# A change to a kernel

A Trainium2 kernel in raw Bass. Each change is traced through the code before it is run; then its result is given, and at the end why.

## The inputs

From the reference program:

~~~python
D_MODEL = 1024
BATCH = 1
SEQ = 256
DEPTH = 2
N_MEM = 256
EPS = 1e-6
ROPE_THETA = 10000.0
ATT_HEADS = 8
ATT_KV_HEADS = 2
ATT_HEAD_DIM = D_MODEL // ATT_HEADS
IDX_HEADS = 4
IDX_DIM = 64
TOPK_MAX = 256
Q_BLOCK = 128
GDN_HEADS = 8
GDN_DK = 128
GDN_DV = 128
CONV_K = 4
CHUNK = 64
XATT_HEADS = 4
XATT_HEAD_DIM = D_MODEL // XATT_HEADS
FF_DIM = -(-8 * D_MODEL // (3 * 256)) * 256
A_Q = ATT_HEADS * ATT_HEAD_DIM
A_KV = ATT_KV_HEADS * ATT_HEAD_DIM
I_Q = IDX_HEADS * IDX_DIM
I_K = IDX_DIM
I_W = IDX_HEADS
B_QK = GDN_HEADS * GDN_DK
B_V = GDN_HEADS * GDN_DV
B_QKV = 2 * B_QK + B_V
B_A = GDN_HEADS
B_B = GDN_HEADS
G_A = A_Q
G_B = B_V
IN_SPLITS = (A_Q, A_KV, A_KV, I_Q, I_K, I_W, B_QKV, B_A, B_B, G_A, G_B)
IN_COLS = A_Q + 2 * A_KV + I_Q + I_K + I_W + B_QKV + B_A + B_B + G_A + G_B
kernel_name = "hybrid_dsa_gdn_parallel_block"
_drawn_inputs = setup_inputs
def setup_inputs(seed: int = 0) -> dict:
    key = jax.random.key(seed)
    ks = jax.random.split(key, 24)
    f32 = jnp.float32
    def dense(k, shape, fan_in):
        return jax.random.normal(k, shape, f32) * (fan_in ** -0.5)
    def gain(k):
        return 1.0 + 0.02 * jax.random.normal(k, (DEPTH, D_MODEL), f32)
    x = jax.random.normal(ks[0], (BATCH, SEQ, D_MODEL), f32)
    mem = jax.random.normal(ks[1], (BATCH, N_MEM, D_MODEL), f32)
    offsets = jax.random.randint(ks[2], (BATCH, 1), 0, 1024, dtype=jnp.int32)
    positions = offsets + jnp.arange(SEQ, dtype=jnp.int32)[None, :]
    dt = jnp.exp(jax.random.uniform(ks[6], (DEPTH, GDN_HEADS), f32,
                                    jnp.log(0.001), jnp.log(0.1)))
    return {
        "x": x,
        "mem": mem,
        "positions": positions,
        "norm_mix_pre": gain(ks[3]),
        "w_in": dense(ks[4], (DEPTH, D_MODEL, IN_COLS), D_MODEL),
        "conv_w": 0.5 * jax.random.normal(ks[5], (DEPTH, CONV_K, B_QKV), f32),
        "a_log": jnp.log(jax.random.uniform(ks[7], (DEPTH, GDN_HEADS), f32, 1.0, 16.0)),
        "dt_bias": dt + jnp.log(-jnp.expm1(-dt)),
        "gdn_norm": 1.0 + 0.02 * jax.random.normal(ks[8], (DEPTH, GDN_DV), f32),
        "w_out": dense(ks[9], (DEPTH, A_Q, D_MODEL), A_Q),
        "norm_mix_post": gain(ks[10]),
        "norm_x_pre": gain(ks[11]),
        "norm_mem": gain(ks[12]),
        "w_xq": dense(ks[13], (DEPTH, D_MODEL, D_MODEL), D_MODEL),
        "w_xkv": dense(ks[14], (DEPTH, D_MODEL, 2 * D_MODEL), D_MODEL),
        "w_xo": dense(ks[15], (DEPTH, D_MODEL, D_MODEL), D_MODEL),
        "norm_x_post": gain(ks[16]),
        "norm_ffn_pre": gain(ks[17]),
        "w_gu": dense(ks[18], (DEPTH, D_MODEL, 2 * FF_DIM), D_MODEL),
        "w_down": dense(ks[19], (DEPTH, FF_DIM, D_MODEL), FF_DIM),
        "norm_ffn_post": gain(ks[20]),
    }
def setup_inputs(seed=0):
    import zlib
    import numpy as np
    out = dict(_drawn_inputs(seed))
    spreads = {}
    factors = {'norm_x_pre': 3.009, 'norm_x_post': 2.948, 'norm_ffn_post': 3.622}
    for name, (base, spread) in spreads.items():
        noise = np.random.default_rng([zlib.crc32(name.encode()), seed]).standard_normal(out[name].shape)
        drawn = base * np.exp(spread * noise) if base else spread * noise
        out[name] = __import__('jax').numpy.asarray(drawn.astype(out[name].dtype))
    for name, factor in factors.items():
        out[name] = (out[name] * factor).astype(out[name].dtype)
    return out
~~~

## The kernel

This version passes the check below. Parts that the changes do not touch are left out, as marked.

~~~python
from contextlib import ExitStack
import numpy as np
import concourse.bass as bass
from concourse import mybir
ALU = mybir.AluOpType
ACT = mybir.ActivationFunctionType
AX_X = mybir.AxisListType.X
F32 = mybir.dt.float32
F32R = mybir.dt.float32r
BF16 = mybir.dt.bfloat16
I32 = mybir.dt.int32
P = 128
D = 1024
KT = D // P
S = 256
# ... lines 16 to 32 left out
COL = dict(zip(SIZES, np.cumsum([0] + list(SIZES.values())[:-1]).tolist()))
HALF = KT * P
FF_SLOTS = FF // 256
TOKENWISE = IDX_HEADS + 2 * G_HEADS
both = lambda part, *which: [(part, i, b) for i in which for b in range(2)]
# ... lines 38 to 49 left out
TOTAL = DEPTH * HALVES
HALF_AT = {key: n for n, key in enumerate(STREAM)}
BLOCK = 32
BLOCKS = P // BLOCK
MATS = TILES * G_HEADS
SOLVERS = MATS * BLOCKS
C_IDENT = 0
# ... lines 57 to 64 stand in the diff
TWO_PI_1 = 6.28125
TWO_PI_2 = 2029.0 / 2 ** 20
TWO_PI_3 = 2 * PI - TWO_PI_1 - TWO_PI_2
PI_BELOW = 3.1415925
TABLE_STEPS = 14
WARM_START = 16
WARM_NORM = (12, 2)
# ... lines 72 to 77 left out
        self.after = {}
        self.layer = 0
class Steps:
    def __init__(self, plan, sem, name):
        self.plan, self.sem, self.name, self.count = plan, sem, name, 0
    def mark(self, what):
        self.count += 1
        self.plan.marks[self.name, self.plan.layer, what] = self.count
        return 1
    def at(self, layer, what):
        return self.sem, self.plan.marks.get((self.name, layer, what), 1)
def program(nc, plan, x_in, mem_in, pos_in, weights, params, pre_gains, post_gains, consts, consts_b, m_dram, t_dram, out):
    with ExitStack() as ctx:
# ... lines 91 to 112 left out
        const_t = sb("const", N_CONST)
# ... lines 114 to 140 left out
        psum = ctx.enter_context(nc.psum_tensor("psum", [P, 8, 512], F32))
# ... lines 142 to 147 left out
        y_parts = feat(y_high_t), feat(y_low_t)
        ox = feat(ox_high_t), feat(ox_low_t)
        ff = tuple(ff_t[:, n:n + 3 * 512].rearrange("p (r k t) -> p r k t", r=3, k=2) for n in (0, 3 * 512))
        vx = vx_t[:, :].rearrange("p (c d) -> p c d", c=TILES)
        rope = rope_t[:, :].rearrange("p (w t) -> p w t", w=4)
        ident = const_t[:, C_IDENT:C_IDENT + P]
        after = const_t[:, C_AFTER:C_AFTER + P]
# ... lines 155 to 161 stand in the diff
        decay_bias = constb_t[:, P:5 * P]
        gates = gates_t[:, :].rearrange("p (k t) -> p k t", t=S)
        conv = conv_t[:, :].rearrange("p (k t) -> p k t", t=S)
        th = th_t[:, :].rearrange("p (b n) -> p b n", b=2)
        sq = sq_t[:, :].rearrange("p (b n) -> p b n", b=2)
        grp = lambda t: t[:, 0:2048].rearrange("p (g h n) -> p g h n", g=4, h=4)
        decay, attn, m_up = grp(decay_t), grp(attn_t), grp(m_t)
# ... lines 169 to 176 left out
        t_up = grp(ra_t)
        q = gates_t[:, 0:2048].rearrange("p (h t) -> p h t", h=HEADS)
        pt0 = rb_t[:, :].rearrange("p (h t) -> p h t", h=HEADS)
        t_low = grp(rb_t)
        p0 = y_t[:, 0:1024].rearrange("p (h s) -> p h s", h=HEADS)
        pt1 = rc_t[:, :].rearrange("p (h t) -> p h t", h=HEADS)
        prod = rc_t[:, :].rearrange("p (g h n) -> p g h n", g=4, h=4)
        g_after = vx_t[:, :].rearrange("p (c h n) -> p c h n", c=TILES, h=G_HEADS)
        rhs = grp(vx_t)
        m_block = vx_t[0:SOLVERS, 1024:2048].rearrange("p (j i) -> p j i", j=BLOCK)
        t_block = sq_t[0:SOLVERS, :].rearrange("p (j i) -> p j i", j=BLOCK)
        t_block_low = sq_t[SOLVERS:2 * SOLVERS, :].rearrange("p (i j) -> p i j", i=BLOCK)
        t_psum = psum[0:SOLVERS, 5:7, :].rearrange("p b (j i) -> p (b j) i", i=BLOCK)
        t_diagonal = psum[0:SOLVERS, 5:7, :].rearrange("p b n -> p (b n)")[:, 0::BLOCK + 1]
# ... lines 191 to 209 left out
        ss2a, more = tiny(2), tiny(2)
# ... lines 211 to 213 left out
        two = lambda: tiny(16).rearrange("p (c h) -> p c h", c=TILES)
# ... lines 215 to 243 left out
        pe_gdn = steps("pe_gdn")
# ... lines 245 to 251 left out
        act_gdn = steps("act_gdn")
# ... lines 253 to 259 left out
        dve_gdn = steps("dve_gdn")
# ... lines 261 to 270 left out
        def bank(what):
            return psum[:, plan.banks.get((plan.layer, what), 0), :]
        angles = y_t[:, 2 * S:6 * S].rearrange("p (w t) -> p w t", w=4)
        def tap(k, block):
            col = R_CONV + 24 * k + block
            return param_t[:, col:col + 1]
        def mem_turned(k):
            return psum[:, 4 + k // 2, (k % 2) * S:(k % 2 + 1) * S]
        def junk(c):
            return (sq_t, th_t)[c][:, :]
        def y_tile(c):
            return psum[:, 4 + 2 * c:6 + 2 * c, :].rearrange("p b n -> p (b n)")
        def cols(ap, n):
            m = ap.shape[-1]
# ... lines 285 to 292 stand in the diff
                if n >= HIGHS:
                    act.wait_ge(slots.sem, n - HIGHS + 1)
                nc.scalar.activation(high[:, n % HIGHS, :], raw[:, n % RAWS, :], ACT.Copy).then_inc(high_ready, 1)
                done[0] = n + 1
        def lows(eng, done, upto, mine):
            for n in range(done[0], min(upto, TOTAL)):
                k = n % RAWS
                if mine(n):
                    eng.wait_ge(high_ready, n + 1)
                    eng.tensor_tensor(low[:, k, :], raw[:, k, :], high[:, n % HIGHS, :].bitcast(F32), ALU.subtract).then_inc(low_ready[k], 1)
# ... lines 303 to 310 left out
        def blocks_of(t, b):
            return t[b * BLOCK:(b + 1) * BLOCK, :].rearrange("p (m n) -> p m n", m=MATS)[:, :, b * BLOCK:(b + 1) * BLOCK]
        def blocks_in(dram, b):
            return bass.AP(dram.tensor, b * MATS * BLOCK * BLOCK, [[BLOCK, BLOCK], [BLOCK * BLOCK, MATS], [1, BLOCK]])
        def ahead(what, extra):
            return plan.after.get((plan.layer, what), 0) + extra
        block = ctx.enter_context(nc.Block())
        @block.sync
        def _(sp):
# ... lines 320 to 326 left out
            sp.dma_start(const_t[:, N_FIRST:], consts[:, N_FIRST:]).then_inc(masks_loaded, 16)
# ... lines 328 to 331 left out
            for c in range(TILES):
                for half in range(2):
                    part = slice(512 * half, 512 * half + 512)
# ... lines 335 to 338 left out
        def _(pe):
# ... lines 340 to 343 left out
            for c in range(TILES):
                pe.wait_ge(mem_dve, c + 1)
                for k in range(KT):
                    tr = pe.transpose(mem_turned(k)[:, c * P:(c + 1) * P], mem_block(kx_t)[:, c, k * P:(k + 1) * P], ident)
                    if c == 1 and k % 2 == 1:
                        tr.then_inc(mem_pe, 1)
            for layer in range(DEPTH):
# ... lines 351 to 354 left out
                def mark(done, what):
                    plan.after[layer, what] = used[0]
                    return done.mark(what)
                def claim(what, reader, banks=range(7)):
                    b = min(banks, key=lambda b: ((b - turn[0]) % 8))
                    turn[0] = (b + 1) % 8
                    if b in last:
                        pe.wait_ge(*last[b][0].at(layer, last[b][1]))
                    last[b] = reader
                    plan.banks[layer, what] = b
                    return psum[:, b, :]
# ... lines 366 to 384 left out
                def wide(key, act, reader, banks=range(7), waits={}):
                    o = claim(key, reader, banks)
                    for b in range(2):
                        mm = wide_half(o[:, b * S:(b + 1) * S], HALF_AT[key + (b,)], act, {} if b else waits)
                        mm.then_inc(slots.sem, mark(slots, key if b else (key, "first")))
# ... lines 390 to 392 left out
                def tall(part, i, act, outs, halves=range(2)):
                    for b in halves:
# ... lines 395 to 402 left out
                        mm.then_inc(slots.sem, mark(slots, (part, i) if b else ((part, i), "first")))
                def tall_end(part, i, act, outs):
                    w = []
                    for c in range(TILES):
                        for b in range(2):
# ... lines 408 to 413 left out
                            if c == 1:
                                mm.then_inc(slots.sem, mark(slots, (part, i) if b else ((part, i), "first")))
# ... lines 416 to 421 left out
                def norm_transposes(which):
                    for c in range(TILES):
                        if which == "ffn":
                            keep_busy(WARM_NORM[c], 1)
                        for half in range(2):
# ... lines 427 to 431 left out
                            for k in range(4):
                                b = 4 * half + k
                                tr = pe.transpose(o[:, k * P:(k + 1) * P], xn[:, c, b * P:(b + 1) * P], ident)
                            tr.then_inc(pe_t.sem, mark(pe_t, what))
# ... lines 436 to 446 left out
                for c in range(TILES):
                    tr = pe.transpose(o[:, c * TOKENWISE:(c + 1) * TOKENWISE], small_feat[:, c * P:(c + 1) * P], ident[0:TOKENWISE, 0:TOKENWISE])
                tr.then_inc(pe_t.sem, mark(pe_t, "small_tok"))
                o = claim(("v", 0), (act_copy, "v"))
                for b in range(2):
# ... lines 452 to 458 left out
                    mm.then_inc(slots.sem, mark(slots, ("v", 0) if b else ("v", "first")))
# ... lines 460 to 480 left out
                def gram(kind, g, other, banks):
# ... lines 482 to 488 left out
                    mm.then_inc(pe_gdn.sem, mark(pe_gdn, what))
                pe.wait_ge(masks_loaded, 32)
                for c in range(TILES):
                    pe.wait_ge(*dve_gate.at(layer, ("g_after", c)))
                    for hh in range(2):
# ... lines 494 to 499 left out
                        mm.then_inc(pe_gdn.sem, mark(pe_gdn, what))
                pe.matmul(misc[:, 32:40], after, g_tok[:, 0, :], start=True, stop=True)
                pe.matmul(misc[:, 40:48], upto, g_tok[:, 1, :], start=True, stop=True)\
                    .then_inc(pe_gdn.sem, mark(pe_gdn, "g_sums"))
                def squares(j):
# ... lines 505 to 511 left out
                    mm.then_inc(pe_gdn.sem, mark(pe_gdn, ("squares", j)))
# ... lines 513 to 528 left out
                pe.wait_ge(*act_gdn.at(layer, "e_cum"))
# ... lines 530 to 532 left out
                def softmax_transposes():
                    for j in range(HEADS // 2):
                        what = ("pt0", j)
                        o = claim(what, (act_att, what), (j,))
                        pe.wait_ge(*act_att.at(layer, ("p", 0, j // 2)))
                        pe.wait_ge(*act_att.at(layer, ("p", 1, j)))
                        for i in range(2):
                            pe.transpose(o[:, i * S:i * S + P], p0[:, 2 * j + i, :], ident)
                            tr = pe.transpose(o[:, i * S + P:(i + 1) * S], p1[:, 2 * j + i, 0:P], ident)
                        tr.then_inc(pe_att.sem, mark(pe_att, what))
                    for j in range(HEADS // 4):
                        what = ("pt1", j)
                        o = claim(what, (act_att, what), (j,))
                        for i in range(4):
                            tr = pe.transpose(o[:, i * P:(i + 1) * P], p1[:, 4 * j + i, P:S], ident)
                        tr.then_inc(pe_att.sem, mark(pe_att, what))
# ... lines 549 to 557 left out
                hold("t_block", (5, 6), (act_gdn, "t_block"))
# ... lines 559 to 563 left out
                def attended():
                    pe.wait_ge(*act_att.at(layer, ("pt1", 1)))
                    pe.wait_ge(*act_copy.at(layer, "v"))
                    for j in range(HEADS // 2):
                        what = ("att", j)
                        grp_kv = 2 * j // (HEADS // KV_HEADS)
                        o = claim(what, (dve_att, what), beside)
# ... lines 571 to 576 left out
                for g in range(4):
# ... lines 578 to 582 left out
                    o = claim(what, (dve_gdn, what), beside)
                    if g == 0:
                        pe.wait_ge(*dve_conv.at(layer, ("silu", 11)))
                    for i in range(4):
                        tr = pe.transpose(o[:, i * P:(i + 1) * P], conv[:, 16 + 4 * hh + i, c * P:(c + 1) * P], ident)
                    tr.then_inc(pe_gdn.sem, mark(pe_gdn, what))
                for hh in range(2):
                    what = ("k_tok", hh)
                    o = claim(what, (dve_gdn, what), beside)
                    for i in range(4):
# ... lines 593 to 630 stand in the diff
                for g in range(4):
                    what = ("t_up", 64, g)
                    o = claim(what, (act_gdn, what))
                    pe.wait_ge(*dve_gdn.at(layer, ("t_low", 64, g)))
                    for i in range(4):
                        tr = pe.transpose(o[0:64, i * 64:(i + 1) * 64], t_low[64:P, g, i, 0:64], ident[64:P, 64:P])
                    tr.then_inc(pe_gdn.sem, mark(pe_gdn, what))
                def solve(g):
                    what = ("solved", g)
                    o = claim(what, (dve_gdn, ("v_new", g)), range(4))
                    pe.wait_ge(*act_gdn.at(layer, ("t_up", 64, g)))
                    pe.wait_ge(*dve_gdn.at(layer, ("v_tok" if g < 2 else "rhs", g)))
                    for i in range(4):
                        mm = pe.matmul(o[:, i * P:(i + 1) * P], t_up[:, g, i, :], rhs[:, g, i, :], start=True, stop=True)
                    mm.then_inc(pe_gdn.sem, mark(pe_gdn, what))
                def read_out(g):
                    what = ("o", g)
                    o = claim(what, (dve_gdn, ("o_norm", g)), (4 + g,))
                    for i in range(4):
                        mm = pe.matmul(o[:, i * P:(i + 1) * P], attn[:, g, i, :], v_new[:, g, i, :], start=True, stop=True)
                    mm.then_inc(pe_gdn.sem, mark(pe_gdn, what))
                for g in range(2):
                    solve(g)
                for g in range(2):
                    what = ("state", g)
                    o = claim(what, (act_gdn, what), range(4))
# ... lines 657 to 660 left out
                    mm.then_inc(pe_gdn.sem, mark(pe_gdn, what))
                for g in range(2):
                    what = ("ks", g)
                    o = claim(what, (dve_gdn, what), range(4))
                    pe.wait_ge(*act_gdn.at(layer, ("state", g)))
# ... lines 666 to 668 left out
                    mm.then_inc(pe_gdn.sem, mark(pe_gdn, what))
                for g in range(2):
                    read_out(g)
                for g in range(2):
                    what = ("qs", g)
                    o = claim(what, (dve_gdn, what), range(4))
# ... lines 675 to 677 left out
                    mm.then_inc(pe_gdn.sem, mark(pe_gdn, what))
# ... lines 679 to 686 left out
                for j in range(G_HEADS // 2):
                    what = ("yb", j)
                    o = claim(what, (dve_part, ("y_low", j)), ((4, 6, 5, 7)[j],))
# ... lines 690 to 692 left out
                    for i in range(2):
                        hd = 2 * j + i
                        for c in range(TILES):
                            tr = pe.transpose(o[:, i * S + c * P:i * S + (c + 1) * P], o_tok[:, 2 * c + hd // 4, hd % 4, :], ident)
                    tr.then_inc(pe_gdn.sem, mark(pe_gdn, what))
# ... lines 698 to 728 left out
                def cross_transposes(hd):
# ... lines 730 to 732 left out
                    for b in range(2):
                        for c in range(TILES):
                            tr = pe.transpose(o[:, b * S + c * P:b * S + (c + 1) * P], px[:, c, hd, b * P:(b + 1) * P], ident)
                    tr.then_inc(pe_x.sem, mark(pe_x, what))
# ... lines 737 to 775 left out
                def down(i):
                    pe.wait_ge(*dve_part.at(layer, ("ff_low", i)))
                    for k in range(2):
# ... lines 779 to 783 left out
                        mm.then_inc(slots.sem, mark(slots, ("down", i) if k else (("down", i), "first")))
                def down_end(i):
                    pe.wait_ge(*dve_part.at(layer, ("ff_low", i)))
                    w = []
                    for c in range(TILES):
                        for half in range(2):
                            for k in range(2):
# ... lines 791 to 794 left out
                                if c == 1 and half == 1:
                                    mm.then_inc(slots.sem, mark(slots, ("down", i) if k else (("down", i), "first")))
                            if (c, half) != (1, 1):
                                mm.then_inc(pe_out.sem, mark(pe_out, ("down", c, half)))
                def first_gate():
# ... lines 800 to 810 left out
                    mm.then_inc(slots.sem, mark(slots, (("gate", 0), "first")))
# ... lines 812 to 824 left out
        def _(act):
            act.dma_start(const_t[:, 0:N_FIRST], consts[:, 0:N_FIRST]).then_inc(consts_loaded, 16)
# ... lines 827 to 846 left out
            for layer in range(DEPTH):
# ... lines 848 to 910 left out
                def copy(out, src, producer, what, done, name, **kw):
                    high_parts(ahead(what, 3))
                    act.wait_ge(*producer.at(layer, what))
                    nc.scalar.activation(out, src, ACT.Copy, **kw).then_inc(done.sem, done.mark(name))
# ... lines 915 to 918 left out
                if layer == 0:
                    for j in range(4):
                        act.wait_ge(mem_low_ready, 2 * j + 2)
                        nc.scalar.activation(flat(mem_feat[:, 2 * j:2 * j + 2, :]), psum[:, 4 + j, :], ACT.Copy).then_inc(mem_act, 1)
# ... lines 923 to 937 left out
                nc.scalar.activation(beta, small[:, :, 12:20], ACT.Tanh, scale=0.5).then_inc(act_gdn.sem, act_gdn.mark("beta"))
                nc.scalar.activation(a_exp, param_t[:, R_ALOG:R_ALOG + 8], ACT.Exp).then_inc(act_gdn.sem, act_gdn.mark("a"))
                act.wait_ge(*dve_gate.at(layer, "abs"))
                nc.scalar.activation(ga_e, ga_abs, ACT.Exp, scale=-1.0).then_inc(act_gdn.sem, act_gdn.mark("e"))
                act.wait_ge(*dve_gate.at(layer, "w"))
                nc.scalar.activation(ga_ln, ga_w, ACT.Ln).then_inc(act_gdn.sem, act_gdn.mark("ln"))
# ... lines 944 to 955 left out
                for c in range(TILES):
                    for hh in range(2):
                        what = ("decay", c, hh)
                        high_parts(ahead(what, 3))
                        act.wait_ge(*pe_gdn.at(layer, what))
                        nc.scalar.activation(flat(decay[:, 2 * c + hh, :, :]), bank(what), ACT.Exp).then_inc(act_gdn.sem, act_gdn.mark(what))
                act.wait_ge(*pe_gdn.at(layer, "g_sums"))
                nc.scalar.activation(e_last, psum[:, 7, 32:40], ACT.Exp).then_inc(act_gdn.sem, act_gdn.mark("e_last"))
                nc.scalar.activation(e_cum, psum[:, 7, 40:48], ACT.Exp).then_inc(act_gdn.sem, act_gdn.mark("e_cum"))
# ... lines 965 to 977 left out
                def conv_square(j):
                    act.wait_ge(*dve_conv.at(layer, ("silu", j)))
                    if j >= 2:
                        act.wait_ge(*pe_gdn.at(layer, ("squares", j - 2)))
# ... lines 982 to 1023 left out
                for j in range(HEADS // 2):
                    copy(flat(pt0[:, 2 * j:2 * j + 2, :]), bank(("pt0", j)), pe_att, ("pt0", j), act_att, ("pt0", j))
                high_parts(ahead(("bv", 2), 3))
                for j in range(HEADS // 4):
                    copy(flat(pt1[:, 4 * j:4 * j + 4, :]), bank(("pt1", j)), pe_att, ("pt1", j), act_att, ("pt1", j))
                for b in range(BLOCKS):
# ... lines 1030 to 1032 left out
                act.wait_ge(m_stored, 16 * BLOCKS * (layer + 1))
                act.wait_ge(*pe_gdn.at(layer, ("decay", 1, 1)))
                act.dma_start(vx_t[0:SOLVERS, 1024:2048], m_dram).then_inc(m_gathered, 16)
                def gate(part, i, block0):
                    high_parts(ahead((part, i), 3))
                    act.wait_ge(*slots.at(layer, (part, i)))
                    nc.scalar.activation(flat(gates[:, block0 + 2 * i:block0 + 2 * i + 2, :]), bank((part, i)), ACT.Tanh, scale=0.5)\
# ... lines 1040 to 1042 left out
                for i in range(4):
                    gate("gb", i, 8)
                    if i == 0:
                        act.wait_ge(*dve_gdn.at(layer, "t_block"))
                        nc.scalar.activation(t_block_low, t_psum.rearrange("p j i -> p i j"), ACT.Copy).then_inc(act_gdn.sem, act_gdn.mark("t_block_low"))
                        high_parts(ahead(("gb", 1), 1))
                        act.wait_ge(*act_gdn.at(layer, "t_block_low"))
                        act.dma_start(t_dram[SOLVERS:2 * SOLVERS, :], sq_t[SOLVERS:2 * SOLVERS, :]).then_inc(low_stored, 16)
                        nc.scalar.activation(t_block, t_psum, ACT.Copy).then_inc(act_gdn.sem, act_gdn.mark("t_block"))
                        act.wait_ge(*act_gdn.at(layer, "t_block"))
                        act.dma_start(t_dram[0:SOLVERS, :], sq_t[0:SOLVERS, :]).then_inc(up_stored, 16)
                    if i == 1:
                        act.wait_ge(low_stored, 16 * (layer + 1))
                        act.wait_ge(zeros_ready, 2 * (layer + 1))
                        for b in range(BLOCKS):
                            act.dma_start(blocks_of(rb_t, b), blocks_in(t_dram, BLOCKS + b)).then_inc(low_loaded, 16)
                    if i == 2:
# ... lines 1060 to 1067 stand in the diff
                         pe_gdn, ("t_up", 64, g), act_gdn, ("t_up", 64, g))
                mem_highs(1)
                load_gain(0)
                for g in range(2):
                    copy(flat(state[:, 4 * g:4 * g + 4, :]), bank(("state", g)), pe_gdn, ("state", g), act_gdn, ("state", g))
                for g in range(4):
                    high_parts(ahead(("o", g), 3))
# ... lines 1075 to 1077 left out
                    else:
                        act.wait_ge(*pe_gdn.at(layer, ("o", g)))
                        act.wait_ge(*dve_gdn.at(layer, ("rhs", 2 + g)))
                    nc.scalar.activation(th[:, g % 2, :], bank(("o", g)), ACT.Square).then_inc(act_gdn.sem, act_gdn.mark(("o_sq", g)))
                keys_half_out(1)
                keys_out(3)
                for j in range(G_HEADS // 2):
                    act.wait_ge(*dve_gdn.at(layer, ("y", j)))
                    nc.scalar.activation(flat(y_parts[0][:, 2 * j:2 * j + 2, :]), bank(("yb", j)), ACT.Copy)\
# ... lines 1087 to 1092 left out
                def cross_query(hd):
                    copy(flat(qx[:, 2 * hd:2 * hd + 2, :]), bank(("xq", hd)), slots, ("xq", hd), act_copy, ("xq", hd), scale=-X_DH ** -0.5)
# ... lines 1095 to 1101 left out
                def cross_transposed(hd):
                    copy(pxt[:, :, hd, :], bank(("xpt", hd)).rearrange("p (b t) -> p b t", b=TILES), pe_x, ("xpt", hd), act_att, ("xpt", hd))
                def cross_out(hd):
                    copy(flat(ox[0][:, 2 * hd:2 * hd + 2, :]), bank(("ox", hd)), pe_x, ("ox", hd), act_att, ("ox", hd))
# ... lines 1106 to 1219 left out
        def _(dve):
# ... lines 1221 to 1269 left out
            for layer in range(DEPTH):
# ... lines 1271 to 1274 left out
                def prenorm(which, row, between=None):
                    dve.wait_ge(pre_loaded, 16 * (3 * layer + row + 1))
# ... lines 1277 to 1284 left out
                    for c in range(TILES):
                        for half in range(2):
# ... lines 1287 to 1290 left out
                            V.tensor_tensor(h[1][:, to[0], to[1]], bank(what).rearrange("p (k t) -> p k t", k=4),
                                            h[0][:, to[0], to[1]].bitcast(F32), ALU.subtract).then_inc(dve_part.sem, dve_part.mark(("h_low", which, c, half)))
                def postnorm(part, product, row, final=False):
# ... lines 1294 to 1298 left out
                    if product != "down":
                        low_parts(ahead((product, 1), 2))
                        dve.wait_ge(gain_loaded, 16 * (3 * layer + row + 1))
# ... lines 1302 to 1304 left out
                    else:
                        low_parts(ahead((product, 0, 0), 1))
                        dve.wait_ge(gain_loaded, 16 * (3 * layer + row + 1))
# ... lines 1308 to 1359 left out
                link(V.tensor_copy(after_psum, after), dve_gate, "after")
# ... lines 1361 to 1364 left out
                dve.wait_ge(*act_gdn.at(layer, "e"))
# ... lines 1366 to 1369 left out
                dve.wait_ge(*act_gdn.at(layer, "ln"))
# ... lines 1371 to 1455 left out
                dve.wait_ge(*pe_gdn.at(layer, ("squares", 3)))
# ... lines 1457 to 1460 left out
                def gram(kind, g, dst, scale):
                    c, hh = g // 2, g % 2
                    low_parts(ahead((kind, g), 2))
                    dve.wait_ge(*act_gdn.at(layer, ("decay", c, hh)))
                    dve.wait_ge(*pe_gdn.at(layer, (kind, g)))
# ... lines 1466 to 1470 left out
                for j in (8, 9):
                    conv_step(j)
                    for g in (2 * j - 16, 2 * j - 15):
                        gram("kk", g, m_up, m_scale)
                conv_step(10)
                low_parts(ahead(("squares", 7), 2))
                dve.wait_ge(*pe_gdn.at(layer, ("squares", 7)))
                link(V.tensor_scalar(ss_kq[:, :, 8:16], ss_psum[:, :, 8:16], 4 * EPS, None, ALU.add), dve_gdn, "ss_q")
                dve.wait_ge(*pool_gdn.at(layer, "rk"))
                dve.wait_ge(*act_gdn.at(layer, "e_last"))
# ... lines 1481 to 1488 left out
                def eliminate(steps):
                    for k in steps:
                        n, m = k, BLOCK - 1 - k
                        rest = t_psum[:, 0:n, k + 1:BLOCK]
                        tmp = t_tmp[:, 0:n * m].rearrange("p (c i) -> p c i", c=n)
                        link(V.tensor_tensor(tmp, t_psum[:, 0:n, k:k + 1].broadcast_to([SOLVERS, n, m]),
                                             m_block[:, k:k + 1, k + 1:BLOCK].broadcast_to([SOLVERS, n, m]), ALU.mult), dve_gdn, ("outer", k))
                        ins = V.tensor_tensor(rest, rest, tmp, ALU.subtract)
                        link(ins, dve_gdn, "t_block" if k == BLOCK - 2 else ("rest", k))
                for g in range(4):
# ... lines 1499 to 1505 left out
                    for part in range(2):
                        low_parts(ahead(("kq", g), 2 + part))
                        first = 1 + 4 * (2 * g + part)
                        eliminate(range(first, min(first + 4, BLOCK - 1)))
                for j in range(HEADS // 2):
# ... lines 1511 to 1514 left out
                    V.scalar_tensor_tensor(out=flat(y[:, 2 * j:2 * j + 2, :]), in0=flat(gates[:, 2 * j:2 * j + 2, :]), scalar=1.0,
                                           in1=bank(("att", j)), op0=ALU.add, op1=ALU.mult).then_inc(dve_att.sem, dve_att.mark(("att", j)))
                def by_head(out, what, scale, name):
                    low_parts(ahead(what, 2))
                    dve.wait_ge(*pe_gdn.at(layer, what))
                    V.tensor_tensor(out, bank(what).rearrange("p (h n) -> p h n", h=4), cols(scale, P), ALU.mult)\
                        .then_inc(dve_gdn.sem, dve_gdn.mark(name))
                for g in range(4):
# ... lines 1523 to 1539 stand in the diff
                        .then_inc(dve_gdn.sem, dve_gdn.mark(("mt", 64, g)))
                for g in range(4):
                    dve.wait_ge(*pe_gdn.at(layer, ("tmt", 64, g)))
                    t = t_low[64:P, g, :, 0:64]
                    V.tensor_tensor(t, t, bank(("tmt", 64, g))[64:P, 0:256].rearrange("p (h n) -> p h n", h=4), ALU.subtract)\
                        .then_inc(dve_gdn.sem, dve_gdn.mark(("t_low", 64, g)))
                for g in range(2):
                    by_head(v_new[:, g, :, :], ("solved", g), d_k[:, 0, 4 * g:4 * g + 4], ("v_new", g))
                for g in range(2):
# ... lines 1549 to 1551 left out
                    V.tensor_tensor(rhs[:, 2 + g, :, :], rhs[:, 2 + g, :, :], pred, ALU.subtract).then_inc(dve_gdn.sem, dve_gdn.mark(("rhs", 2 + g)))
# ... lines 1553 to 1561 left out
                for g in range(4):
                    c, hh = g // 2, g % 2
                    s4 = slice(4 * hh, 4 * hh + 4)
                    if g == 3:
                        o_norm(0)
                    if g >= 2:
                        dve.wait_ge(*pe_gdn.at(layer, ("o", g)))
                        V.tensor_tensor(bank(("o", g)), bank(("o", g)), sq[:, g % 2, :], ALU.add)\
                            .then_inc(dve_gdn.sem, dve_gdn.mark(("o", g)))
                    dve.wait_ge(*act_gdn.at(layer, ("o_sq", g)))
# ... lines 1572 to 1576 left out
                def y_low(j):
                    dve.wait_ge(*act_part.at(layer, ("y", j)))
                    V.tensor_tensor(flat(y_parts[1][:, 2 * j:2 * j + 2, :]), bank(("yb", j)),
                                    flat(y_parts[0][:, 2 * j:2 * j + 2, :]).bitcast(F32), ALU.subtract).then_inc(dve_part.sem, dve_part.mark(("y_low", j)))
                for j in range(G_HEADS // 2):
                    low_parts(ahead(("yb", j), 2))
                    dve.wait_ge(*pe_gdn.at(layer, ("yb", j)))
                    dve.wait_ge(*act_gate.at(layer, ("gb", j)))
                    o = bank(("yb", j))
                    link(V.scalar_tensor_tensor(out=o, in0=flat(gates[:, 8 + 2 * j:10 + 2 * j, :]), scalar=1.0,
                                                in1=o, op0=ALU.add, op1=ALU.mult), dve_gdn, ("yb", j))
                    V.scalar_tensor_tensor(out=o, in0=o, scalar=half_gdn, in1=flat(y[:, 2 * j:2 * j + 2, :]), op0=ALU.mult, op1=ALU.add)\
# ... lines 1589 to 1604 left out
                def ox_low(hd):
                    low_parts(ahead(("ox", hd), 2))
                    dve.wait_ge(*act_att.at(layer, ("ox", hd)))
                    V.tensor_tensor(flat(ox[1][:, 2 * hd:2 * hd + 2, :]), bank(("ox", hd)), flat(ox[0][:, 2 * hd:2 * hd + 2, :]).bitcast(F32), ALU.subtract)\
# ... lines 1609 to 1619 left out
                for i in range(FF_SLOTS):
# ... lines 1621 to 1629 left out
                    V.tensor_tensor(ff[1][:, i % 3, :, :].rearrange("p k t -> p (k t)"), bank(("up", i)),
                                    ff[0][:, i % 3, :, :].rearrange("p k t -> p (k t)").bitcast(F32), ALU.subtract)\
# ... lines 1632 to 1639 left out
    return t[:, :].rearrange("p (c d) -> p c d", c=TILES)
def flat(ap):
    return ap.rearrange("p a b -> p (a b)")
def constants():
    i = np.arange(P)
    c = np.zeros((P, N_CONST), np.float32)
    c[:, C_IDENT:C_IDENT + P] = np.eye(P)
# ... lines 1647 to 1654 stand in the diff
        c[:, sgn] = np.where(i % d < d // 2, 1.0, -1.0)
    c[:, C_ONE] = 1.0
    c[:, C_EPS] = EPS
    c[:, C_NEGHALF:C_NEGHALF + 16] = -0.5
    b = np.zeros((P, 5 * P), np.float32)
    b[:, 0:P] = np.eye(P)
    b[:, P:] = np.tile(np.where(i[None, :] < i[:, None], NEG, 0.0), (1, 4))
    return c, b.astype(mybir.dt.np(BF16))
def lay_out(inputs):
    w = {k: np.asarray(v) for k, v in inputs.items()}
    stream = np.zeros((DEPTH, HALVES, P, HALF), np.float32)
    def blocks(m):
        return m.reshape(-1, P, m.shape[1]).transpose(1, 0, 2)
    for layer in range(DEPTH):
        w_in = w["w_in"][layer]
        part = lambda name: w_in[:, COL[name]:COL[name] + SIZES[name]]
        tokenwise = np.concatenate([part("iw"), part("ba"), part("bb")], 1)
# ... lines 1672 to 1675 left out
        for (name, i, b), n in HALF_AT.items():
            to = stream[layer, n]
            if name == "small":
                piece = blocks(np.concatenate([tokenwise, np.zeros((D, 64 - TOKENWISE), np.float32), part("ik")], 1))
                to.reshape(P, KT, P)[:, :, 0:piece.shape[2]] = piece
            elif name == "v":
                to[:] = blocks(part("v")[512 * b:512 * (b + 1)]).reshape(P, HALF)
            elif name == "down":
                to[:] = w["w_down"][layer][256 * i + P * b:256 * i + P * (b + 1)]
            elif name in tall:
                row = 512 * (i % 2) + 256 * b
                to[:] = blocks(tall[name][row:row + 256, 512 * (i // 2):512 * (i // 2 + 1)]).reshape(P, HALF)
            else:
                col = 256 * i + P * b
                to[:] = blocks(mats[name][:, col:col + P]).reshape(P, HALF)
    params = np.zeros((DEPTH + 1, P, N_PARAM), np.float32)
    for layer in range(DEPTH):
# ... lines 1693 to 1699 left out
    post = np.zeros((3 * DEPTH, D), np.float32)
    pre = np.zeros((3 * DEPTH + 1, D), np.float32)
    for layer in range(DEPTH):
        for row, name in enumerate(("norm_mix_pre", "norm_x_pre", "norm_ffn_pre")):
            pre[3 * layer + row] = w[name][layer]
        for row, name in enumerate(("norm_mix_post", "norm_x_post", "norm_ffn_post")):
            post[3 * layer + row] = w[name][layer]
    return stream.reshape(DEPTH * HALVES, P, HALF), params, pre, post
def kernel(**inputs):
# ... lines 1709 to 1712 left out
    arrays = {"x": np.asarray(inputs["x"])[0], "mem": np.asarray(inputs["mem"])[0], "positions": np.asarray(inputs["positions"]),
# ... lines 1714 to 1724 left out
~~~

## The check

Each version is built for the chip and then run in the instruction-level simulator with its race detector on. The run must end, and the outputs must be finite and agree with the reference within bounds. A version can fail by a data race, a semaphore race, a deadlock, NaN or inf, wrong values, a read of memory that it has not written, or a refusal by the build. The simulator fills memory that was never written with NaN and refuses most reads of bytes that still belong to an earlier tile.

## Change 1, to the kernel above

~~~diff
--- before.py
+++ after.py
@@ -57,8 +57,8 @@
 C_INV_A = P
 C_INV_I, C_SGN_A, C_SGN_I, C_ONE, C_EPS, C_NEGHALF = (C_INV_A + n for n in range(1, 7))
 N_FIRST = C_NEGHALF + 16
-C_AFTER, C_UPTO, C_IDXBIAS, C_LEVEL = (N_FIRST + n * P for n in range(4))
-N_CONST = C_LEVEL + 64
+C_AFTER, C_UPTO, C_IDXBIAS = (N_FIRST + n * P for n in range(3))
+N_CONST = C_IDXBIAS + P
 R_CONV, R_MEM, R_GDN, R_DT, R_ALOG = 0, 96, 104, 105, 113
 N_PARAM = 121
 PI = 3.141592653589793
@@ -155,7 +155,6 @@
         upto = const_t[:, C_UPTO:C_UPTO + P]
         idx_bias = const_t[:, C_IDXBIAS:C_IDXBIAS + P]
         one = const_t[:, C_ONE:C_ONE + 1]
-        level_mask = const_t[:, C_LEVEL:C_LEVEL + 64]
         eps_col = const_t[:, C_EPS:C_EPS + 1]
         neghalf = const_t[:, C_NEGHALF:C_NEGHALF + 16]
         ident_b = constb_t[:, 0:P]
@@ -285,8 +284,6 @@
             return ap.unsqueeze(2).broadcast_to([P, m, n])
         def heads(ap, m):
             return ap.unsqueeze(1).broadcast_to([P, m, ap.shape[-1]])
-        def even(t, s):
-            return t.rearrange("p h (b w c) -> p (h b) w c", w=2, c=s)[:, :, 0, :]
         def highs(act, done, upto):
             for n in range(done[0], min(upto, TOTAL)):
                 act.wait_ge(raw_loaded[n % RAWS], 16 * (n // RAWS + 1))
@@ -593,38 +590,38 @@
                         tr = pe.transpose(o[:, i * P:(i + 1) * P], conv[:, 4 * hh + i, 0:P], ident)
                     tr.then_inc(pe_gdn.sem, mark(pe_gdn, what))
                 pe.wait_ge(low_loaded, 16 * BLOCKS * (layer + 1))
-                for g in range(4):
-                    what = ("mt", 32, g)
-                    o = claim(what, (dve_gdn, what))
-                    for i in range(4):
-                        mm = pe.matmul(o[:, i * 64:(i + 1) * 64], m_up[:, g, i, :], even(t_low[:, g, i:i + 1, :], 32), start=True, stop=True)
-                    mm.then_inc(pe_gdn.sem, mark(pe_gdn, what))
+                def by_pair(what, reader, act):
+                    o = claim(what, reader)
+                    for n in range(8):
+                        g, i = 2 * what[2] + n // 4, n % 4
+                        for p in range(2):
+                            last_one = act(o, n, g, i, 2 * BLOCK * p, 2 * BLOCK * p + BLOCK)
+                    last_one.then_inc(pe_gdn.sem, mark(pe_gdn, what))
+                def at_rows(t, row, g, i, col):
+                    return t[row:row + BLOCK, g, i, col:col + BLOCK]
+                for hf in range(2):
+                    by_pair(("mt", 32, hf), (dve_gdn, ("mt", 32, hf)), lambda o, n, g, i, first, second: pe.matmul(
+                        o[second:second + BLOCK, n * BLOCK:(n + 1) * BLOCK], at_rows(m_up, first, g, i, second), at_rows(t_low, first, g, i, first), start=True, stop=True))
                 pe.wait_ge(up_loaded, 16 * BLOCKS * (layer + 1))
-                for g in range(4):
-                    what = ("tmt", 32, g)
-                    o = claim(what, (dve_gdn, ("t_low", 32, g)))
-                    pe.wait_ge(*dve_gdn.at(layer, ("mt", 32, g)))
-                    for i in range(4):
-                        mm = pe.matmul(o[:, i * 64:(i + 1) * 64], t_up[:, g, i, :], prod[:, g, i, :], start=True, stop=True)
-                    mm.then_inc(pe_gdn.sem, mark(pe_gdn, what))
-                for g in range(4):
-                    what = ("t_up", 32, g)
-                    o = claim(what, (act_gdn, what))
-                    pe.wait_ge(*dve_gdn.at(layer, ("t_low", 32, g)))
-                    for i in range(4):
-                        tr = pe.transpose(o[:, i * P:(i + 1) * P], t_low[:, g, i, :], ident)
-                    tr.then_inc(pe_gdn.sem, mark(pe_gdn, what))
-                for g in range(4):
-                    what = ("mt", 64, g)
-                    o = claim(what, (dve_gdn, what))
-                    for i in range(4):
-                        mm = pe.matmul(o[64:P, i * 64:(i + 1) * 64], m_up[0:64, g, i, 64:P], t_low[0:64, g, i, 0:64], start=True, stop=True)
-                    mm.then_inc(pe_gdn.sem, mark(pe_gdn, what))
+                for hf in range(2):
+                    pe.wait_ge(*dve_gdn.at(layer, ("mt", 32, hf)))
+                    by_pair(("tmt", 32, hf), (dve_gdn, ("t_low", 32, hf)), lambda o, n, g, i, first, second: pe.matmul(
+                        o[second:second + BLOCK, n * BLOCK:(n + 1) * BLOCK], at_rows(t_up, second, g, i, second), at_rows(prod, second, g, i, 0), start=True, stop=True))
+                for hf in range(2):
+                    pe.wait_ge(*dve_gdn.at(layer, ("t_low", 32, hf)))
+                    by_pair(("t_up", 32, hf), (act_gdn, ("t_up", 32, hf)), lambda o, n, g, i, first, second: pe.transpose(
+                        o[0:BLOCK, (first * 4 + n * BLOCK):(first * 4 + (n + 1) * BLOCK)], at_rows(t_low, second, g, i, first), ident[second:second + BLOCK, second:second + BLOCK]))
+                    for g in (2 * hf, 2 * hf + 1):
+                        what = ("mt", 64, g)
+                        o = claim(what, (dve_gdn, what))
+                        for i in range(4):
+                            mm = pe.matmul(o[64:P, i * 64:(i + 1) * 64], m_up[0:64, g, i, 64:P], t_low[0:64, g, i, 0:64], start=True, stop=True)
+                        mm.then_inc(pe_gdn.sem, mark(pe_gdn, what))
                 for g in range(4):
                     what = ("tmt", 64, g)
                     o = claim(what, (dve_gdn, ("t_low", 64, g)))
                     pe.wait_ge(*dve_gdn.at(layer, ("mt", 64, g)))
-                    pe.wait_ge(*act_gdn.at(layer, ("t_up", 32, g)))
+                    pe.wait_ge(*act_gdn.at(layer, ("t_up", 32, g // 2)))
                     for i in range(4):
                         mm = pe.matmul(o[64:P, i * 64:(i + 1) * 64], t_up[64:P, g, i, 64:P], prod[64:P, g, i, :], start=True, stop=True)
                     mm.then_inc(pe_gdn.sem, mark(pe_gdn, what))
@@ -1060,8 +1057,11 @@
                         act.wait_ge(up_stored, 16 * (layer + 1))
                         for b in range(BLOCKS):
                             act.dma_start(blocks_of(ra_t, b), blocks_in(t_dram, b)).then_inc(up_loaded, 16)
-                for g in range(4):
-                    copy(flat(t_up[:, g, :, :]), bank(("t_up", 32, g)), pe_gdn, ("t_up", 32, g), act_gdn, ("t_up", 32, g))
+                for hf in range(2):
+                    for first in (0, 2 * BLOCK):
+                        copy(t_up[first:first + BLOCK, 2 * hf:2 * hf + 2, :, first + BLOCK:first + 2 * BLOCK],
+                             bank(("t_up", 32, hf))[0:BLOCK, 4 * first:4 * first + 256].rearrange("p (g h n) -> p g h n", g=2, h=4),
+                             pe_gdn, ("t_up", 32, hf), act_gdn, ("t_up", 32, hf) if first else ("t_up_first", hf))
                 mem_highs(0)
                 for g in range(4):
                     copy(t_up[0:64, g, :, 64:P], bank(("t_up", 64, g))[0:64, 0:256].rearrange("p (h n) -> p h n", h=4),
@@ -1523,17 +1523,21 @@
                     by_head(rhs[:, g, :, :], ("v_tok", g), v_scale[:, g // 2, 4 * (g % 2):4 * (g % 2) + 4], ("v_tok", g))
                 for g in range(2):
                     by_head(k_dec[:, 4 * g:4 * g + 4, :], ("k_tok", g), k_scale0[:, 4 * g:4 * g + 4], ("k_tok", g))
-                for g in range(4):
-                    low_parts(ahead(("mt", 32, g), 2))
-                    dve.wait_ge(*pe_gdn.at(layer, ("mt", 32, g)))
-                    V.tensor_tensor(prod[:, g, :, :], bank(("mt", 32, g))[:, 0:256].rearrange("p (h n) -> p h n", h=4),
-                                    heads(level_mask, 4), ALU.mult).then_inc(dve_gdn.sem, dve_gdn.mark(("mt", 32, g)))
-                for g in range(4):
-                    low_parts(ahead(("tmt", 32, g), 2))
-                    dve.wait_ge(*pe_gdn.at(layer, ("tmt", 32, g)))
-                    t = even(t_low[:, g, :, :], 32)
-                    V.tensor_tensor(t, t, bank(("tmt", 32, g))[:, 0:256].rearrange("p (b c) -> p b c", c=32), ALU.subtract)\
-                        .then_inc(dve_gdn.sem, dve_gdn.mark(("t_low", 32, g)))
+                blocks = lambda what, rows: bank(what)[rows, 0:256].rearrange("p (g h n) -> p g h n", g=2, h=4)
+                for hf in range(2):
+                    low_parts(ahead(("mt", 32, hf), 2))
+                    dve.wait_ge(*pe_gdn.at(layer, ("mt", 32, hf)))
+                    for second in (BLOCK, 3 * BLOCK):
+                        rows = slice(second, second + BLOCK)
+                        V.tensor_copy(prod[rows, 2 * hf:2 * hf + 2, :, 0:BLOCK], blocks(("mt", 32, hf), rows))\
+                            .then_inc(dve_gdn.sem, dve_gdn.mark(("mt", 32, hf) if second > BLOCK else ("mt_first", hf)))
+                for hf in range(2):
+                    low_parts(ahead(("tmt", 32, hf), 2))
+                    dve.wait_ge(*pe_gdn.at(layer, ("tmt", 32, hf)))
+                    for second in (BLOCK, 3 * BLOCK):
+                        rows = slice(second, second + BLOCK)
+                        V.tensor_scalar(t_low[rows, 2 * hf:2 * hf + 2, :, second - BLOCK:second], blocks(("tmt", 32, hf), rows), -1.0, None, ALU.mult)\
+                            .then_inc(dve_gdn.sem, dve_gdn.mark(("t_low", 32, hf) if second > BLOCK else ("t_low_first", hf)))
                 for g in range(4):
                     dve.wait_ge(*pe_gdn.at(layer, ("mt", 64, g)))
                     V.tensor_copy(prod[64:P, g, :, :], bank(("mt", 64, g))[64:P, 0:256].rearrange("p (h n) -> p h n", h=4))\
@@ -1647,8 +1651,6 @@
     c[:, C_AFTER:C_AFTER + P] = i[:, None] > i[None, :]
     c[:, C_UPTO:C_UPTO + P] = i[:, None] <= i[None, :]
     c[:, C_IDXBIAS:C_IDXBIAS + P] = np.where(i[None, :] > i[:, None], NEG, 0.0)
-    k = np.concatenate([np.arange(2 * BLOCK * b, 2 * BLOCK * b + BLOCK) for b in range(BLOCKS // 2)])
-    c[:, C_LEVEL:C_LEVEL + 64] = i[:, None] // BLOCK == k[None, :] // BLOCK + 1
     for col, sgn, d in ((C_INV_A, C_SGN_A, DH), (C_INV_I, C_SGN_I, IDX_DIM)):
         inv = np.float32(THETA) ** (-np.arange(d // 2, dtype=np.float32) * np.float32(2) / np.float32(d))
         c[:, col] = inv[i % (d // 2)]
~~~

### Trace

1. The hunks in diff order.
   - Constants: `C_LEVEL` goes, and `N_CONST` becomes `C_IDXBIAS + P`.
   - The `level_mask` view and helper `even` go.
   - PE: four-group loops at level 32 become two halves `hf` through `by_pair`, on 32x32 blocks. `("mt",64,g)` moves inside the `t_up` loop. The wait before `("tmt",64,g)` becomes `("t_up",32,g//2)`.
   - ACT: four full copies into `t_up` become four block copies.
   - DVE: the masked multiply becomes two copies per half into `prod`, and the subtract becomes a multiply by -1.0 into `t_low`.
   - Host: the mask values go.

2. Constants. `C_AFTER`, `C_UPTO` and `C_IDXBIAS` keep their offsets, `N_FIRST + n*P` for n = 0, 1, 2. The host writes each, and `const_t[:, N_FIRST:]` loads from the same offset, now 64 columns shorter. All printed uses of the mask and of `even` are removed. Uses in omitted lines cannot be checked.

3. Algebra of `("mt",32,hf)`. For n=0, hf=0: g=0, i=0. With p=0, first=0 and second=32: `o[32:64, 0:32]` = m_up[0:32, 32:64].T @ t_low[0:32, 0:32]. With p=1, first=64 and second=96. For n=7, hf=1: g=3, i=3, columns 224:256. The old mask kept row block 1 with k block 0 and row block 3 with k block 2. These are the same two blocks, because `t_low` is block diagonal there. The product then sits in 0:32 for both row blocks, where the old one put the second pair in 32:64.

4. Does the reader follow that new column? The DVE copies write `prod[rows, 2*hf:2*hf+2, :, 0:BLOCK]` for rows 32:64 and 96:128. The tmt operand is `at_rows(prod, second, g, i, 0)`, so it does. The stationary operand t_up[second, second] is the loaded diagonal block, after `up_loaded`. The output is on rows `second`, columns n*32. DVE stores -1 times it at `t_low` columns 0:32 for rows 32:64, and columns 64:96 for rows 96:128. Old code subtracted from a block outside the diagonal that had been zeroed, so the values agree.

5. Transpose. Input t_low[second, first] with `ident[second, second]`, both on the same 32 partitions. Output is `o[0:32, first*4+n*32]`: first=0 fills 0:256 and first=64 fills 256:512, exactly one bank. ACT reads `4*first:4*first+256` and writes t_up[first:first+32, two groups, :, first+32:first+64]. With first=64 that is rows 64:96, columns 96:128, which is correct for the transposed block. Every PSUM byte read was written: columns 0:256 on rows 32:64 and 96:128 for DVE, all 512 on rows 0:32 for ACT.

6. The old copy rewrote the whole of `t_up`. Who now supplies the remaining zeros? The removed `("tmt",32,g)` product already read `t_up[:, g, i, :]` in full with K=128 before any such copy, so off-diagonal bytes had to be written by then, and had to be zero in rows 32:64 and 96:128, the ones the mask kept in `prod`. ACT also waits `zeros_ready` at 2*(layer+1) before its loads. Upper block 0:64 by 64:128 is still written by the `("t_up",64,g)` copies. `solve` therefore reads defined values. The zeroing lines themselves are left out.

7. Hazards on `prod`. mt 64 writes `prod[64:P]`, overlapping rows 96:128 that tmt 32 reads. DVE waits pe `("mt",64,g)`, which PE issues after both tmt 32 halves, and the Trainium skill's page "TensorE: Matmul & The Clock Gate" states that matmuls complete in program order. That closes it. `pt1` shares the buffer; its use in `attended` precedes the level-32 products on PE, and DVE waits a PE mark after it.

8. Semaphore names. The last of each pair carries the waited name: `second > BLOCK` marks `("mt",32,hf)` and `("t_low",32,hf)`, and `first` nonzero marks `("t_up",32,hf)`. The earlier instructions count under `mt_first`, `t_low_first` and `t_up_first`, so a wait at the later count includes both. mt 64 for g=2hf and 2hf+1 reads t_low[0:64] after the wait on `("t_low",32,hf)`. tmt 64 with g=3 waits `("t_up",32,1)`, which is marked. Omitted lines that wait an old name with index 2 or 3 cannot be judged.

9. Deadlock over banks. The claims run mt0, mt1, tmt0, tmt1, tu0, m64_0, m64_1, then tu1, m64_2, m64_3, tmt64_0 onward over seven banks. tu1 reuses mt0's bank, drained by DVE earlier. m64_3 reuses tmt0's, whose reader is t_low 0. tmt64_1 reuses tu0's, read by ACT. tmt64_2 reuses m64_0's: DVE copies it once PE has issued it, and it needs nothing later. No new stream half is consumed here, so `ahead` bounds stay level. No cycle appears.

10. Legality. Start partitions are 0, 32, 64 and 96 with 32 rows. DVE and ACT patterns have three free dims, and PSUM data is fp32. `prod` and `t_low` blocks lie in the same quadrants as their PSUM sources, and ACT moves a 32-row block from 0 to 64. GpSimd touches none of it.

11. Row tiles in one bank. mt uses (0,32) and (64,96), and tmt (32,32) and (96,96): outputs in different quadrants. The `t_up` transposes use row tiles 32 and 96, alternating over p, both into quadrant 0 of one bank. Is this a conflict? The skill's page "PSUM — Partial Sum Buffer" says two TensorE writes from different row tiles of one tiling mode into one bank x quadrant raise `PSUM_COLLISION`. On silicon this is a real hazard. The columns are disjoint and one in-order queue issues both, so no byte is accessed unordered. The Trainium skill does not say whether the simulator checks this pair. The point stays open.

12. Forecast. Values, marks, banks and zeros all close. The riskiest access is the pair of transposes in step 11. If any check covers PE row tiles, the failure is a PSUM conflict. Otherwise disjoint columns and `last_one.then_inc` order every reader. A pass is the more likely outcome, with that reservation.

Verdict before the run: it passes the check (chance of passing: 66 in 100).

### Result

The version failed with a data race.

~~~text
PsumBankConflict: PSUM bank conflict (core 0): PE WRITE(psum) and the earlier PE WRITE(psum) both use PSUM bank 2, partitions 0-31, and nothing orders them: the earlier instruction is PE instruction #1737 and engine PE is only synchronized with PE instructions through #1720. PSUM collision: two Tensor Engine matmuls from different row tiles (stationary operands at SBUF partitions 32 and 96, tiling mode 32x128) write the same PSUM bank quadrant (partitions 0-31 and 0-31) without ordering. The PE array runs different row tiles of one tiling mode concurrently; on trn2 this is NRT error 1004 (PSUM_COLLISION) at 4 or more fp32 columns per matmul and silently wrong sums at 1-2 columns.
Prior Instruction I-2671 :  PE Matmult wait:S[dve_gdn]>=83 out=[dt.float32@psum_set+1024:[[4096, 32], [1, 32]]] in=[dt.float32@sb_const_57_set+17120:[[534, 32], [1, 32]], dt.float32@sb_region_b_72_set+65536:[[2048, 32], [1, 32]]] start_tensor_calc=True stop_tensor_calc=True is_transpose=True tile_size=(32, 32) tile_position=(32, 0) 
Current Instruction I-2672 :  PE Matmult out=[dt.float32@psum_set+1280:[[4096, 32], [1, 32]]] in=[dt.float32@sb_const_57_set+51360:[[534, 32], [1, 32]], dt.float32@sb_region_b_72_set+196672:[[2048, 32], [1, 32]]] start_tensor_calc=True stop_tensor_calc=True is_transpose=True tile_size=(32, 32) tile_position=(96, 0) 
~~~

## Trying a fix

Step 11 found this: `tile_position` (32, 0) and (96, 0), offsets 1024 and 1280, are the first two `t_up` transposes in bank 2, partitions 0-31. The repair can separate their quadrants; putting each output on rows `first` does so and matches the rows that ACT writes.

~~~diff
--- before.py
+++ after.py
@@ -611,5 +611,5 @@
                     pe.wait_ge(*dve_gdn.at(layer, ("t_low", 32, hf)))
                     by_pair(("t_up", 32, hf), (act_gdn, ("t_up", 32, hf)), lambda o, n, g, i, first, second: pe.transpose(
-                        o[0:BLOCK, (first * 4 + n * BLOCK):(first * 4 + (n + 1) * BLOCK)], at_rows(t_low, second, g, i, first), ident[second:second + BLOCK, second:second + BLOCK]))
+                        o[first:first + BLOCK, n * BLOCK:(n + 1) * BLOCK], at_rows(t_low, second, g, i, first), ident[second:second + BLOCK, second:second + BLOCK]))
                     for g in (2 * hf, 2 * hf + 1):
                         what = ("mt", 64, g)
@@ -1061,5 +1061,5 @@
                     for first in (0, 2 * BLOCK):
                         copy(t_up[first:first + BLOCK, 2 * hf:2 * hf + 2, :, first + BLOCK:first + 2 * BLOCK],
-                             bank(("t_up", 32, hf))[0:BLOCK, 4 * first:4 * first + 256].rearrange("p (g h n) -> p g h n", g=2, h=4),
+                             bank(("t_up", 32, hf))[first:first + BLOCK, 0:256].rearrange("p (g h n) -> p g h n", g=2, h=4),
                              pe_gdn, ("t_up", 32, hf), act_gdn, ("t_up", 32, hf) if first else ("t_up_first", hf))
                 mem_highs(0)
~~~

Row tile 32 now writes only partitions 0-31 and row tile 96 only 64-95, as separate as the outputs of the `mt` and `tmt` products, which the run got past. ACT reads columns 0:256 on exactly those rows, all written. Claims, marks and counts stay the same. The new risk is a transpose with its output at partition 64; a later fault in the narrower blocks could also show. Both look unlikely. Chance of passing: 86 in 100.

The patched version was refused by the build.

~~~text
DOES NOT COMPILE: (Matmult: I-2672)Source Kernel "kernel:"File "kernel.py",line 612 [INTERNAL_ERROR] [NCC_IBIR151] PSUM partition on transpose matrix multiplication outputs must be 0, got partition 64 instead!
[cut]
~~~

### A second try, on top of the first

The first try's patch fell short: its cause stands, as the message is a build refusal, not a verdict on the bank conflict. The message, cut after its first frames, says that a transpose's PSUM output must start at partition 0, and got 64. The patch made `pe.transpose` write `o[first:first + BLOCK, ...]`; for p=1, `first` is 64, and I-2672 is that instruction. The other printed transposes start at row 0. The repair can keep the separate quadrants without transpose mode. A plain matmul gives `lhsT.T @ rhs`: with the `t_low` block as `lhsT` and the 32x32 `ident` block as `rhs`, that is the transposed block. The `mt` products already write plain matmuls to partitions 32 and 96, so only this call changes, and the ACT read stays as patched.

~~~diff
--- before.py
+++ after.py
@@ -610,6 +610,6 @@
                 for hf in range(2):
                     pe.wait_ge(*dve_gdn.at(layer, ("t_low", 32, hf)))
-                    by_pair(("t_up", 32, hf), (act_gdn, ("t_up", 32, hf)), lambda o, n, g, i, first, second: pe.transpose(
-                        o[first:first + BLOCK, n * BLOCK:(n + 1) * BLOCK], at_rows(t_low, second, g, i, first), ident[second:second + BLOCK, second:second + BLOCK]))
+                    by_pair(("t_up", 32, hf), (act_gdn, ("t_up", 32, hf)), lambda o, n, g, i, first, second: pe.matmul(
+                        o[first:first + BLOCK, n * BLOCK:(n + 1) * BLOCK], at_rows(t_low, second, g, i, first), ident[second:second + BLOCK, second:second + BLOCK], start=True, stop=True))
                     for g in (2 * hf, 2 * hf + 1):
                         what = ("mt", 64, g)
~~~

A plain matmul is outside the transpose rule, and its outputs at 0 and 64 keep row tiles 32 and 96 in separate quadrants. Both operands start on the same partitions, and the reader, marks and banks do not change. The risks are rounding in the product with the identity, where each sum has one nonzero term, and a fault past instruction #1737 that no run has reached. Neither looks likely to fail the check. Chance of passing: 88 in 100.

The patched version passed the check.

The run confirms both parts of the repair: no bank conflict and no refused transpose, with values inside the bounds; the patched version was not run on a chip. It cures the fault, since row tiles 32 and 96 now write different quadrants. No wait or bank is added. It gives up transpose mode for these blocks and relies on the product with `ident` instead. No other printed place needs the same repair.

## Why change 1 failed

The deciding rule stands on the page "PSUM — Partial Sum Buffer": two row tiles may not write one bank and quadrant at once, disjoint columns or not. Before the change each level-32 transpose took all 128 rows of `t_low[:, g, i, :]`, so only one row tile was in use.

The second rule comes from the build: a float32 transpose's PSUM output starts at partition 0, while a plain float32 matmul may start at another quadrant.

A chip would be harmed by the unrepaired version: the page measured the collision error at 4 or more fp32 columns per matmul, and these have 32.

The trace in hindsight. Step 11 found the exact pair and quoted the rule, then set it aside: "one in-order queue issues both, so no byte is accessed unordered". That treats issue order and disjoint columns as enough. The PSUM page measured the collision between two TensorE writes, and says that it is for software to synchronise row tiles. The printed lambda, with `second` 32 then 96 and no wait between, settled it before the run. Step 12 then weighed a stated hardware error as a reservation on a pass; its "Values, marks, banks and zeros all close" is false for the banks.

Step 5 checked the bank's columns, "exactly one bank", without asking which row tiles filled it. Step 10's check of start partitions does not concern which row tiles share a bank.

Step 11's clearing of mt and tmt holds: their outputs land in quadrants 1 and 3, and the patched version keeps both.

To carry over. When a change cuts a matmul or transpose into blocks on different row tiles, of 32 rows or of 64, list for each PSUM bank and quadrant the start partitions of the stationary operands that write it. Two from different row tiles of one tiling mode, with no wait between, can collide, even at disjoint columns on the one PE queue. When the cure moves an output to another quadrant, check that the instruction may start there: a float32 transpose may not.
